# A change to a kernel

A Trainium2 kernel in raw Bass. Each change is traced through the code before it is run; then its result is given, and at the end why.

## The inputs

From the reference program:

~~~python
D_MODEL = 1024
BATCH = 1
SEQ = 256
DEPTH = 2
CHUNK = 64
N_MIXERS = 2
N_LAYERS_A = (DEPTH + 1) // 2
N_LAYERS_B = DEPTH // 2
SGU_BLOCK = 128
SGU_WIDTH = 2 * D_MODEL
SGU_GROUPS = 16
SGU_GROUP_DIM = SGU_WIDTH // SGU_GROUPS
RWKV_HEAD_DIM = 64
RWKV_HEADS = D_MODEL // RWKV_HEAD_DIM
DECAY_LORA = 64
AAA_LORA = 64
MV_LORA = 32
GATE_LORA = 128
FFN_HIDDEN = 4 * D_MODEL
RMS_EPS = 1e-6
LN_EPS = 1e-5
GN_EPS = 64e-5
DEPTH_2 = 1
ATTN_HEADS = 8
HEAD_DIM = 64
ATTN_WIDTH = ATTN_HEADS * HEAD_DIM
Q_BLOCK = 128
POOL_WINDOWS = (2, 4, 8, 16)
POOL_GROUPS = len(POOL_WINDOWS)
POOL_WIDTH = D_MODEL - ATTN_WIDTH
POOL_GROUP_DIM = POOL_WIDTH // POOL_GROUPS
IN_WIDTH = 3 * ATTN_WIDTH + ATTN_HEADS + POOL_WIDTH
N_EXPERT_GROUPS = 4
EXPERTS_PER_GROUP = 8
TOP_K_EXPERT = 2
D_EXPERT = 256
N_MOD = 6
EPS = 1e-6
NEG_INF = -1e30
FGATE_BIAS_INIT = 3.0
_drawn_inputs = setup_inputs
def setup_inputs(seed=0):
    out = dict(first_inputs(seed))
    for name, value in second_inputs(seed + 1).items():
        if name != "x":
            out[name + "_2"] = value
    return out
def setup_inputs(seed=0):
    import zlib
    import numpy as np
    out = dict(_drawn_inputs(seed))
    spreads = {}
    factors = {'sgu_b_in': 4.034,
     'sgu_ln_g': 3.485,
     'sgu_ln_b': 6.029,
     'rwkv_w_lora_a': 8.0,
     'rwkv_w_lora_b': 8.0,
     'rwkv_a0': 3.892,
     'rwkv_k_k': 4.035,
     'rwkv_k_a': 3.482,
     'rwkv_ln_g': 4.721,
     'rwkv_ln_b': 7.67,
     'norm_mix_g_2': 8.0,
     'norm_ffn_g_2': 4.723,
     'norm_final_g_2': 8.534,
     'b_fgate_2': 37.508,
     'pool_scale_2': 2.828,
     'b_router_group_2': 8.0,
     'b_router_expert_2': 8.0}
    for name, (base, spread) in spreads.items():
        noise = np.random.default_rng([zlib.crc32(name.encode()), seed]).standard_normal(out[name].shape)
        drawn = base * np.exp(spread * noise) if base else spread * noise
        out[name] = __import__('jax').numpy.asarray(drawn.astype(out[name].dtype))
    for name, factor in factors.items():
        out[name] = (out[name] * factor).astype(out[name].dtype)
    return out
~~~

## The kernel

This version passes the check below. Parts that the changes do not touch are left out, as marked.

~~~python
from contextlib import ExitStack
import numpy as np
import concourse.bass as bass
from concourse import mybir
F32 = mybir.dt.float32
F32R = mybir.dt.float32r
ALU = mybir.AluOpType
ACT = mybir.ActivationFunctionType
AX = mybir.AxisListType
P = 128
SEQ, D = 256, 1024
TT = SEQ // P
KT = D // P
SGU = 2 * D
SG = SGU // P
FFN = 4 * D
# ... lines 17 to 34 left out
RING = 4
AHEAD = 3
SLOT = 2048
# ... lines 38 to 58 left out
def shape_constants():
    c = np.zeros((P, NCST), np.float32)
# ... lines 61 to 84 left out
def pool_matrices():
    out = np.zeros((PG, SEQ, SEQ), np.float32)
# ... lines 87 to 92 left out
def attention_constants():
    t, s = np.arange(P)[:, None], np.arange(P)[None, :]
    diag = np.where(s <= t, 0.0, NEG)
    mask = np.concatenate([diag, np.zeros((P, P)), diag], 1)
    cum = (np.arange(SEQ)[:, None] <= np.arange(SEQ)[None, :]) * 1.0
    cum = cum.reshape(TT, P, SEQ).transpose(1, 0, 2).reshape(P, TT * SEQ)
    rows = np.zeros((P, 2 + AH))
# ... lines 100 to 110 left out
def build(nc, a, out):
    with ExitStack() as ctx:
        sems = {}
        def sem(name):
            if name not in sems:
                sems[name] = ctx.enter_context(nc.semaphore(name))
            return sems[name]
# ... lines 118 to 125 left out
        whi = [sb(f"whi{i}", SLOT, F32R) for i in range(RING)]
        wlo = [sb(f"wlo{i}", SLOT, F32R) for i in range(RING)]
# ... lines 128 to 136 left out
        zeros, zero_cols = zeros_bf[:, :], zeros_bf[:, 0:1].to_broadcast([P, 512])
# ... lines 138 to 166 left out
        HhT, HlT = tiles(Hh[:, :]), tiles(Hl[:, :])
# ... lines 168 to 200 left out
        def quarter(q):
            return slice(8 * (q // 2) + q % 2, 8 * (q // 2) + 8, 2)
# ... lines 203 to 267 left out
        ps = ctx.enter_context(nc.psum_tensor("ps", [P, 8, 512], F32))
        x_part, acc_done = sem("x_part"), sem("acc_done")
        ACC_BEFORE = {"sgu_out": 0, "ffn0": 3, "rwkv_o": 27, "ffn1": 30, "out2": 54}
# ... lines 271 to 277 left out
        hi_done, lo_done, used = sem("hi_done"), sem("lo_done"), sem("pieces_done")
        def piece(ring, n, k):
            return ring[n % RING][:, :].rearrange("p (k n) -> p k n", k=k)
# ... lines 281 to 288 left out
        def _(sp):
            def load(n, src, i=None, k=KT, per=0):
# ... lines 291 to 294 left out
                sp.dma_start(piece(raw, n, k), src).then_inc(raw_in[n % RING], 16)
# ... lines 296 to 308 left out
            def ffn_loads(layer, n):
                with sp.Fori(0, FFN // 512) as i:
# ... lines 311 to 353 left out
            for b in range(4):
                for j in range(3):
# ... lines 356 to 358 left out
                    else:
                        sp.wait_ge(used, PIECES - RING + n % RING + 1)
                    expert_part(j, b, b)
            with sp.Fori(0, EXPERTS // 4 - 1) as i:
# ... lines 363 to 378 left out
        def _(pool):
            def lo(n, i=None):
                pool.wait_ge(hi_done, n + 1 if i is None else i * RING + (n + 1))
                pool.tensor_tensor(wlo[n % RING][:, :], raw[n % RING][:, :],
                                   whi[n % RING][:, :].bitcast(F32), ALU.subtract).then_inc(lo_done, 1)
# ... lines 384 to 386 left out
            with pool.Fori(1, FIRST["rwkv_o"] // RING) as i:
                for n in range(RING):
                    lo(n, i)
            pool.wait_ge(used, FIRST["rwkv_o"])
# ... lines 391 to 402 left out
            with pool.Fori(FIRST["rwkv_o"] // RING, PIECES // RING) as i:
# ... lines 404 to 406 left out
        def _(act):
            def hi(n, i=0, per=0):
                if isinstance(i, int):
# ... lines 410 to 413 left out
                    if n >= RING:
                        act.wait_ge(used, n - RING + 1)
                else:
                    act.wait_ge(raw_in[n % RING], i * (16 * per // RING) + 16 * (n // RING + 1))
                    act.wait_ge(used, i * per + (n - RING + 1))
                act.activation(whi[n % RING][:, :], raw[n % RING][:, :], ACT.Copy).then_inc(hi_done, 1)
            def squares(m, version):
                for t in range(TT):
                    if version == 0:
                        act.wait_ge(sem(f"x_in{t}"), 16)
                        act.wait_ge(sem("zeros"), 1)
# ... lines 425 to 440 left out
                        ins.then_inc(sem("norm_hi"), 1)
            act.wait_ge(sem("zeros"), 1)
# ... lines 443 to 449 left out
            gains(0, HhT, lambda j: colv("norm_mix0", j))
# ... lines 451 to 463 left out
            for c in range(8):
                act.wait_ge(used, FIRST["sgu_u"] + c + 1)
# ... lines 466 to 473 left out
            def gate_hi(q):
                act.wait_ge(sem("gate_prod"), q + 1)
                if q >= 2:
                    act.wait_ge(used, FIRST["sgu_out"] + q - 1)
# ... lines 478 to 485 left out
            def ffn(layer, n):
                m = 1 if layer == 0 else 3
                squares(m, m)
                gains(m, HhT, lambda j: colv(f"norm_ffn{layer}", j))
# ... lines 490 to 502 left out
                def step(i):
                    for j in range(4):
                        if j < 2:
                            act.wait_ge(used, i * 4 + (n + j + 1))
                            r = slot(4)[:, 512 * j:512 * (j + 1)]
                            act.activation(r, ps[:, 4 + j, :], ACT.Relu).then_inc(sem("ffn_relu"), 1)
                            act.wait_ge(sem("ffn_relu"), i * 2 + (16 * layer + j + 1))
                            act.activation(Fh[:, 512 * j:512 * (j + 1)], r, ACT.Square).then_inc(sem("ffn_hi"), 1)
                        hi(n + j + AHEAD, i, per=4)
                with act.Fori(0, FFN // 512 - 1) as i:
                    step(i)
                step(FFN // 512 - 1)
            def rwkv():
# ... lines 516 to 531 left out
                def copies(name, dst):
                    for c in range(4):
                        act.wait_ge(used, FIRST[name] + c + 1)
# ... lines 535 to 557 left out
                for step, (name, t, first) in enumerate(MATRIX_STEPS):
                    if name == "M":
                        continue
                    act.wait_ge(sem("mat_mm"), step + 1)
                    if name == "B":
                        act.wait_ge(sem("mat_done"), step + 1)
# ... lines 564 to 573 left out
                def by_heads(q):
                    return slice(8 * (q % 2), 8 * (q % 2 + 1))
# ... lines 576 to 616 left out
            def gates_and_mixer():
# ... lines 618 to 638 left out
                gains(4, HhT, lambda j: gain2[:, j:j + 1], lambda j: modcol[:, j:j + 1])
                act.wait_ge(sem("gate_mm"), 9)
                act.dma_start(slot(7), a["pool_matrices"]).then_inc(sem("pool_in"), 16)
                for c in range(8):
                    act.wait_ge(used, FIRST["in2"] + c + 1)
# ... lines 644 to 667 left out
            def moe():
# ... lines 669 to 681 left out
                def copy_picked(buf, part, bank):
                    for f in range(2):
                        k = 2 * part + f
                        ins = act.activation(picked[buf][:, k, :], ps[:, bank, QUAD * f:QUAD * (f + 1)],
# ... lines 686 to 707 left out
                with act.Fori(0, EXPERTS // 8) as i:
# ... lines 709 to 711 left out
                with act.If(more > 0):
                    with act.Fori(EXPERTS // 8, (EXPERTS + EXTRA) // 8) as i:
# ... lines 714 to 720 left out
        def _(dve):
# ... lines 722 to 735 left out
            def lows(m, gain):
                for j in range(KT):
                    dve.wait_ge(sem("norm_hi"), 4 * m + j // 2 + 1)
                    dve.scalar_tensor_tensor(HlT[:, j, :], ps[:, 4 + j // 2, 256 * (j % 2):256 * (j % 2 + 1)], gain(j),
                                             HhT[:, j, :].bitcast(F32), ALU.mult, ALU.subtract
                                             ).then_inc(sem("norm_h"), 1)
            def add_to_x(name, last):
                before = ACC_BEFORE[name] + (21 if name in ("ffn0", "ffn1") else 0)
                for b in range(4):
                    if b < 3:
                        dve.wait_ge(acc_done, before + b + 1)
                    else:
                        dve.wait_ge(used, last)
                    dve.tensor_tensor(part(b), ps[:, b, :], part(b), ALU.add).then_inc(x_part, 1)
            do(dve.memset(eps, EPS))
            dve.memset(zeros, 0.0).then_inc(sem("zeros"), 1)
# ... lines 752 to 754 left out
            dve.tensor_tensor(wlo[0][:, :], raw[0][:, :], whi[0][:, :].bitcast(F32), ALU.subtract).then_inc(lo_done, 1)
# ... lines 756 to 760 left out
            for c in range(4):
                dve.wait_ge(used, FIRST["sgu_v"] + 2 * c + 2)
# ... lines 763 to 805 left out
            def gate_low(q):
                at = slice(512 * (q % 2), 512 * (q % 2) + 512)
# ... lines 808 to 816 left out
            def ffn(layer):
# ... lines 818 to 833 left out
                def ada(i, j):
                    section, buf = macc[:, SLOT * j:SLOT * (j + 1)], slot(8 + j)
                    dve.wait_ge(sem(f"ada_in{j}"), i * 16 + 16)
                    if isinstance(i, int):
# ... lines 838 to 842 left out
                def step(i):
                    for j in range(2):
                        squared(i, j)
                        if layer == 1:
                            ada(i, j)
                    if layer == 1:
                        ada(i, 2)
                step(0)
                with dve.Fori(1, FFN // 512) as i:
                    step(i)
# ... lines 853 to 858 left out
            def split(src, ready):
                for q in range(4):
                    both = slice(2 * q, 2 * q + 2)
                    do(dve.tensor_copy(HhT[:, both, :], src[:, both, :]))
                    settle()
                    dve.tensor_tensor(HlT[:, both, :], src[:, both, :], HhT[:, both, :].bitcast(F32),
# ... lines 865 to 867 left out
            def rwkv():
                scales(2)
                for j in range(KT):
                    dve.wait_ge(sem("norm_hi"), 4 * 2 + j // 2 + 1)
# ... lines 872 to 901 left out
                dve.wait_ge(used, FIRST["rwkv_r"])
# ... lines 903 to 921 left out
                dve.wait_ge(used, FIRST["rwkv_v"])
# ... lines 923 to 948 left out
                for step in range(4):
                    name, t, first = MATRIX_STEPS[step]
                    dve.wait_ge(sem("mat_mm"), step + 1)
# ... lines 952 to 977 left out
                def packed(bank, lv):
                    return ps[:, bank, 0:8 * CH // 2].rearrange("p (h b s) -> p h b s", h=8, s=2 ** lv)
# ... lines 980 to 1027 left out
                def state(c, bank):
                    dve.wait_ge(sem("H_mm"), c + 1)
                    decay = wend.rearrange("p (j c) -> p j c", c=NCH)[:, :, c:c + 1].to_broadcast([P, KT, HD])
                    dve.tensor_tensor(r_Z[:, (c + 1) % 2, :, :], ps[:, bank, :].rearrange("p (j v) -> p j v", j=KT), decay,
                                      ALU.mult).then_inc(sem("Z"), 1)
                def carry(c, banks):
                    dve.wait_ge(sem("GR_mm"), c)
                    for half, bank in enumerate(banks):
                        js = slice(4 * half, 4 * half + 4)
                        rt = r_rt[:, js, CH * c:CH * (c + 1)]
                        src = ps[:, bank, :].rearrange("p (j w s) -> p j w s", j=4, w=2)
# ... lines 1039 to 1050 left out
                for b in range(4):
                    group = slice(8 * b, 8 * (b + 1))
# ... lines 1053 to 1096 left out
            def gated_add(m, done, before, last):
                tmp = tiles(slot(7 if m else 4), 4)
                for b in range(4):
                    if m == 0 and b < 3:
                        dve.wait_ge(acc_done, before + b + 1)
# ... lines 1102 to 1107 left out
            def mixer2():
# ... lines 1109 to 1119 left out
                for j in range(KT):
                    dve.wait_ge(sem("norm_hi"), 4 * 4 + j // 2 + 1)
# ... lines 1122 to 1124 left out
                    dve.tensor_tensor(HlT[:, j, :], r_h[:, j, :], HhT[:, j, :].bitcast(F32), ALU.subtract
                                      ).then_inc(sem("norm_h"), 1)
# ... lines 1127 to 1206 left out
                gated_add(0, used, ACC_BEFORE["out2"], PIECES)
            def moe():
# ... lines 1209 to 1221 left out
                def step(*args, **kw):
                    do(dve.tensor_tensor(*args, **kw))
                    settle()
                def first_max(dst, src, top_value, n):
                    desc = cc("descending", 8 - n, n).unsqueeze(1).to_broadcast([P, TT, n])
                    step(dst, src, spread(top_value, n), ALU.is_equal)
                    step(dst, dst, desc, ALU.mult)
                    do(dve.tensor_reduce(rank, dst, AX.X, ALU.max))
                    settle()
                    step(dst, dst, spread(rank, n), ALU.is_equal)
                dve.wait_ge(sem("ro_mm"), 1)
                step(logits, ps[:, 6, 0:72].rearrange("p (t n) -> p t n", t=TT),
# ... lines 1234 to 1238 left out
                step(prod, le, gone.unsqueeze(3).to_broadcast([P, TT, NG, NE]), ALU.mult)
# ... lines 1240 to 1259 left out
                step(w1, w1, top, ALU.mult)
                step(w2, w1, e2, ALU.mult)
# ... lines 1262 to 1302 left out
                step(beyond, beyond, per_token(first), ALU.mult)
                step(at_slot, at_slot, per_token(base), ALU.add)
                step(at_slot, at_slot, beyond, ALU.add)
                step(sel1, sel1, at_slot, ALU.mult)
                step(sel2, sel2, at_slot, ALU.mult)
# ... lines 1308 to 1334 left out
                def two_quads(i):
                    for q in range(2):
                        for pr in range(2):
# ... lines 1338 to 1351 left out
                                dve.tensor_scalar(Grs[1 - q][:, :], Gw[1 - q], 0.0, None, ALU.is_gt
                                                  ).then_inc(sem("one_hot"), 1)
                                dve.wait_ge(sem("slots12"), i * 2 + (q + 1))
                            dve.wait_ge(sem("e_silu"), i * 4 + (m + 1))
                            dve.tensor_tensor(e_hid, ps[:, 6, DE:2 * DE].rearrange("p (f k) -> p k f", k=2), e_silu,
                                              ALU.mult).then_inc(sem("e_hid"), 1)
                            if pr == 0:
                                dve.wait_ge(sem("scatter_tp"), i * 2 + (q + 1))
                                dve.tensor_scalar(scatter[q][:, :], ps[:, 7, :], 0.0, None, ALU.is_gt)
                                dve.tensor_reduce(wslot[:, q, :], ps[:, 7, :].rearrange("p (b n) -> p b n", b=2), AX.X,
                                                  ALU.add).then_inc(sem("scatter_copied"), 1)
                            dve.wait_ge(sem("hidT_mm"), i * 4 + (m + 1))
                            dve.tensor_copy(e_hidT, ps[:, 6, 0:DE].rearrange("p (k s) -> p k s", k=2)
                                            ).then_inc(sem("e_hidT"), 1)
                            dve.wait_ge(sem("Y_hi"), i * 4 + (m + 1))
                            for half in range(2):
                                h = slice(512 * half, 512 * (half + 1))
                                ins = dve.scalar_tensor_tensor(Yl[:, h], ps[:, 4 + half, :], wslot[:, q, pr:pr + 1],
                                                               Yh[:, h].bitcast(F32), ALU.mult, ALU.subtract)
                            ins.then_inc(sem("Y_lo"), 1)
                settle()
                with dve.Fori(0, EXPERTS // 8) as i:
                    two_quads(i)
                dve.wait_ge(sem("moe_index"), 1)
                more = dve.value_load(moe_index[0:1, EXTRA:EXTRA + 1], min_val=0, max_val=EXTRA)
                with dve.If(more > 0):
                    with dve.Fori(EXPERTS // 8, (EXPERTS + EXTRA) // 8) as i:
                        two_quads(i)
                gated_add(1, sem("moe_done"), 0, 0)
                dve.wait_ge(sem("fin_in"), 32)
                for t in range(TT):
                    dve.wait_ge(sem("norm_std"), TT * nth("g") + t - 1)
                    do(dve.reciprocal(rstd[:, t:t + 1], std[:, t:t + 1]))
                    settle()
                    dve.scalar_tensor_tensor(Xv[:, t, :], Xv[:, t, :], rstd[:, t:t + 1], finrow, ALU.mult, ALU.mult
                                             ).then_inc(sem("out_ready"), 1)
            def transposed_split(name, dh, dl):
                for q in range(4):
                    dve.wait_ge(sem(f"{name}_tp"), q + 1)
                    both = slice(2 * q, 2 * q + 2)
                    src = ps[:, 4 + q, :].rearrange("p (f t) -> p f t", f=2)
                    do(dve.tensor_copy(dh[:, both, :], src))
                    settle()
                    dve.tensor_tensor(dl[:, both, :], src, dh[:, both, :].bitcast(F32),
                                      ALU.subtract).then_inc(sem(f"{name}_T"), 1)
            ffn(0)
            rwkv()
            ffn(1)
            mixer2()
            moe()
        @block.tensor
        def _(pe):
            def mm3(o, sh, sl, mh, ml, start, stop):
                pe.matmul(o, sh, mh, start=start, stop=False, skip_group_check=True)
                pe.matmul(o, sh, ml, start=False, stop=False, skip_group_check=True)
                return pe.matmul(o, sl, mh, start=False, stop=stop, skip_group_check=True)
            def have(n, i=None, per=0):
                pe.wait_ge(lo_done, n + 1 if i is None else i * per + (n + 1))
                return n
            def feature_tiles(n, bank, xh, xl, wait_k=None):
                wh, wl = piece(whi, n, KT), piece(wlo, n, KT)
                for f in range(2):
                    for k in range(KT):
                        if wait_k and f == 0:
                            wait_k(k)
                        c = slice(P * f, P * (f + 1))
# ... lines 1418 to 1427 stand in the diff
                        ins = mm3(ps[:, bank + t, :], xh[:, 4 * half + k, c], xl[:, 4 * half + k, c],
                                  wh[:, k, :], wl[:, k, :], half == 0 and k == 0, half == 1 and k == 3)
                return ins
            def accumulate(n, xh, xl, first, last, mark=False):
                wh, wl = piece(whi, n, 2), piece(wlo, n, 2)
                for t in range(TT):
                    for half in range(2):
                        for k in range(2):
                            c = slice(P * t, P * (t + 1))
                            w = slice(512 * half, 512 * (half + 1))
                            ins = mm3(ps[:, 2 * t + half, :], xh[:, k, c], xl[:, k, c], wh[:, k, w], wl[:, k, w],
                                      first and k == 0, last and k == 1)
                        if 2 * t + half == 3:
                            ins.then_inc(used, 1)
                        elif mark:
                            ins.then_inc(acc_done, 1)
            def norm(m):
                x = scaled_x if m == 4 else Xv
                order = "p (j k) -> p k j" if m == 5 else "p (k j) -> p k j"
                for t in range(TT):
                    pe.wait_ge(sem("norm_xn"), TT * m + t + 1)
                    for j in range(KT):
                        ins = pe.matmul(ps[:, 4 + j // 2, 256 * (j % 2) + P * t:256 * (j % 2) + P * (t + 1)],
                                        x[:, t, :].rearrange(order, k=KT)[:, j, :], tiles(diag[:, :], TT)[:, t, :],
                                        start=True, stop=True)
# ... lines 1453 to 1459 stand in the diff
                n = have(FIRST["sgu_v"] + c)
                if c >= 4 and c % 2 == 0:
                    pe.wait_ge(sem("v_biased"), c // 2 - 1)
                token_tiles(n, 2 * (c // 2 % 2), HhT, HlT, c % 2, h_ready if c < 2 else None).then_inc(used, 1)
            for c in range(8):
                n = have(FIRST["sgu_u"] + c)
                if c >= 4:
                    pe.wait_ge(sem("u_gelu"), c - 3)
                feature_tiles(n, 4 + c % 4, HhT, HlT).then_inc(used, 1)
                if c == 0:
                    pe.wait_ge(sem("ws_masked"), 1)
                    pe.wait_ge(sem("v_biased"), 4)
                    pe.wait_ge(sem("cst_in"), 16)
                    for q in range(4):
                        ins = pe.matmul(ps[:, q, :], cc("ones"), slot(10)[:, 512 * q:512 * (q + 1)], start=True, stop=True)
                    ins.then_inc(sem("rowsum_mm"), 1)
            v = slot(5, 2).rearrange("p (t d) -> p t d", t=TT)
            def gate(q):
                for g in (2 * q, 2 * q + 1):
                    for t in range(TT):
                        o = ps[:, 4 + q % 4, 256 * (g % 2) + P * t:256 * (g % 2) + P * (t + 1)]
                        ins = pe.matmul(o, v[:, t, P * g:P * (g + 1)], slot(10)[:, P * g:P * (g + 1)],
                                        start=True, stop=True)
                ins.then_inc(sem("gate_mm"), 1)
            pe.wait_ge(sem("v_norm"), TT)
            for q in range(4):
                pe.wait_ge(sem("u_gelu"), 4 + q + 1)
                gate(q)
            pe.wait_ge(sem("gate_b"), 1)
            for q in range(8):
                n = have(FIRST["sgu_out"] + q)
                pe.wait_ge(sem("gate_y"), q + 1)
                at = slice(512 * (q % 2), 512 * (q % 2) + 512)
                accumulate(n, tiles(Ah[:, at], 2), tiles(Al[:, at], 2), q == 0, q == 7, q == 7)
                if q + 4 < 8:
                    gate(q + 4)
            def ffn(layer, base):
                m = 1 if layer == 0 else 3
# ... lines 1498 to 1512 stand in the diff
                        for t in range(TT):
                            ins = pe.transpose(ps[:, 4 + q, 256 * (j % 2) + P * t:256 * (j % 2) + P * (t + 1)],
                                               src[:, t, P * j:P * (j + 1)], ident)
                    ins.then_inc(sem(f"{name}_tp"), 1)
            def fp32_k(o, w, x, k_tiles=KT):
                for k in range(k_tiles):
                    ins = pe.matmul(o, w[:, k, :], x[:, k, :], start=k == 0, stop=k == k_tiles - 1)
                return ins
            def rwkv():
                norm(2)
                pe.wait_ge(sem("lora_in"), 80)
                pe.wait_ge(sem("xs"), 1)
                fp32_k(ps[0:64, 0, 0:SEQ], r_la[:, :, 0:64], r_xs).then_inc(sem("lora_mm"), 1)
                pe.wait_ge(sem("xs"), 2)
                fp32_k(ps[64:128, 1, 0:SEQ], r_la[:, :, 64:128], r_xsa).then_inc(sem("lora_mm"), 1)
                pe.wait_ge(sem("xs"), 3)
                fp32_k(ps[:, 2, 0:SEQ], r_la[:, :, 128:256], r_xsg).then_inc(sem("lora_mm"), 1)
                for m, what in enumerate("wa"):
                    rows = slice(64 * m, 64 * (m + 1))
                    pe.wait_ge(sem("lora_mid"), m + 1)
                    for q in range(4):
                        if m:
                            pe.wait_ge(sem("lora_sigmoid"), q + 1)
                        for j in (2 * q, 2 * q + 1):
                            ins = pe.matmul(ps[:, 4 + q, 256 * (j % 2):256 * (j % 2 + 1)],
                                            r_lb[rows, P * j:P * (j + 1)], r_mid[rows, :], start=True, stop=True)
                        ins.then_inc(sem("lora2_mm"), 1)
                def xs_ready(before):
                    return lambda k: pe.wait_ge(sem("xs"), before + k // 2 + 1) if k % 2 == 0 else None
                for c in range(4):
                    n = have(FIRST["rwkv_k"] + c)
                    pe.wait_ge(sem("lora_sigmoid"), 4 + c + 1)
                    feature_tiles(n, 4 + c, HhT, HlT, xs_ready(3) if c == 0 else None).then_inc(used, 1)
                pe.wait_ge(sem("squares_done"), 1)
                for j in range(KT):
                    ins = pe.matmul(ps[0:HEADS, 3, 0:SEQ], cc("head16", 14 - 2 * j, HEADS), r_tmp[:, j, :],
                                    start=j == 0, stop=j == KT - 1)
                ins.then_inc(sem("kk_sum_mm"), 1)
                pe.wait_ge(sem("headrows_in"), 16)
                pe.wait_ge(sem("kk_rinv"), 1)
                for q in range(4):
                    for j in (2 * q, 2 * q + 1):
                        ins = pe.matmul(ps[:, q, 256 * (j % 2):256 * (j % 2 + 1)], r_headrows[:, P * j:P * (j + 1)],
                                        r_norm, start=True, stop=True)
                    ins.then_inc(sem("rinv_mm"), 1)
                for c in range(4):
                    n = have(FIRST["rwkv_r"] + c)
                    pe.wait_ge(sem("rwkv_copied"), c + 1)
                    feature_tiles(n, 4 + c, HhT, HlT, xs_ready(7) if c == 0 else None).then_inc(used, 1)
                for c in range(4):
                    n = have(FIRST["rwkv_v"] + c)
                    pe.wait_ge(sem("rwkv_copied"), 4 + 2 * (c // 2) + 2)
                    token_tiles(n, 4 + 2 * (c // 2), HhT, HlT, c % 2, xs_ready(11) if c < 2 else None).then_inc(used, 1)
                pe.wait_ge(sem("squares_done"), 2)
                for j in range(KT):
                    for t in range(TT):
                        ins = pe.matmul(ps[:, 3, 16 * t + 2 * j:16 * t + 2 * j + 2], r_prod[:, j, P * t:P * (t + 1)],
                                        cc("head2"), start=True, stop=True)
                ins.then_inc(sem("bonus_mm"), 1)
                pe.wait_ge(sem("scaled"), 1)
                def matrix(step):
                    name, t, first = MATRIX_STEPS[step]
                    if step == 1:
                        pe.wait_ge(sem("bonus_copied"), 1)
                        pe.wait_ge(sem("rwkv_copied"), 12)
                    if step == 3:
                        pe.wait_ge(sem("mat_done"), 1)
                        pe.wait_ge(sem("mat_copied"), 2)
                    if step == 4:
                        pe.wait_ge(sem("mat_done"), 3)
                        pe.wait_ge(sem("mat_copied"), 4)
                    if step == 5:
                        pe.wait_ge(sem("mat_copied"), 8)
                    for j in range(KT):
                        for g in range(2):
                            f = slice(HD * g, HD * (g + 1))
                            for c in (2 * t, 2 * t + 1):
                                tok, rows = slice(CH * c, CH * (c + 1)), slice(CH * (c % 2), CH * (c % 2 + 1))
# ... lines 1591 to 1605 left out
                def token_major(src):
                    for q in range(4):
                        def product(bank):
                            for j in range(4 * (q % 2), 4 * (q % 2) + 4):
                                ins = pe.transpose(bank[:, P * (j % 4):P * (j % 4 + 1)],
# ... lines 1611 to 1613 left out
                def gate_features():
                    pe.wait_ge(sem("headrows_in"), 32)
                    pe.wait_ge(sem("g_sigmoid"), 1)
                    for q in range(4):
                        def product(bank):
                            for f in range(2):
                                j = 2 * q + f
                                ins = pe.matmul(bank[:, SEQ * f:SEQ * (f + 1)], r_gb[:, P * j:P * (j + 1)], gsig,
# ... lines 1622 to 1624 left out
                def bonus_features():
                    pe.wait_ge(sem("v_parts"), 4)
                    for q in range(4):
                        def product(bank):
                            for f in range(2):
                                j = 2 * q + f
                                for t in range(TT):
                                    ins = pe.transpose(bank[:, SEQ * f + P * t:SEQ * f + P * (t + 1)],
# ... lines 1633 to 1635 left out
                for step in range(6):
                    matrix(step)
                pe.wait_ge(sem("mat_copied"), 12)
                token_major(r_bt)
                def units(g):
                    for h in range(8 * (g % 2), 8 * (g % 2) + 8):
                        for half in range(2):
                            yield h, slice(CH * half, CH * (half + 1)), slice(CH * (h % 8), CH * (h % 8 + 1))
                def unit_blocks(i):
                    for j in range(KT):
                        for half in range(2):
                            yield 2 * j + i % 2, slice(CH * half, CH * (half + 1)), slice(CH // 2 * j, CH // 2 * (j + 1))
# ... lines 1648 to 1650 left out
                for lv in range(1, 6):
# ... lines 1652 to 1684 left out
                    if lv == 4:
                        pe.wait_ge(sem("mat_masked"), 3)
                        pe.wait_ge(sem("v_parts"), 8)
                        for g in range(4):
                            def product(bank):
                                for h, rows, at in units(g):
                                    ins = pe.matmul(bank[rows, at], r_Aak[rows, g // 2, h, :],
# ... lines 1692 to 1694 left out
                def chunk(c):
                    return c // 2, slice(CH * (c % 2), CH * (c % 2 + 1)), slice(CH * c, CH * (c + 1))
                def head(h):
                    return slice(HD * (h % 2), HD * (h % 2 + 1)), h // 2
# ... lines 1699 to 1713 left out
                def cleared(bank):
                    pe.matmul(ps[:, bank, :], zeros, zero_cols, start=True, stop=False, skip_group_check=True)
                def added(c, bank, last):
                    t, rows, _ = chunk(c)
                    cleared(bank)
                    for h in range(HEADS):
                        f, j = head(h)
                        o = ps[f, bank, HD * j:HD * (j + 1)]
                        pe.matmul(o, r_btm[rows, t, h, :], r_PS[rows, t, h, 1, :], start=False, stop=False,
                                  skip_group_check=True)
                        ins = pe.matmul(o, r_ktm[rows, t, h, :], r_v[rows, t, HD * h:HD * (h + 1)], start=False, stop=last,
                                        skip_group_check=True)
                    return ins
                def carried(c, bank):
# ... lines 1728 to 1730 left out
                    for h in range(HEADS):
                        f, j = head(h)
                        ins = pe.matmul(ps[f, bank, HD * j:HD * (j + 1)], r_GT[f, c, j, :], r_Z[f, c % 2, j, :],
                                        start=False, stop=True, skip_group_check=True)
# ... lines 1735 to 1742 left out
                def outputs(c, banks):
                    t, rows, _ = chunk(c)
                    if c % 2 == 0:
                        for bank in banks:
                            cleared(bank)
                    for h in range(HEADS):
                        o = ps[rows, banks[h % 2], HD * (h // 2):HD * (h // 2 + 1)]
                        pe.matmul(o, r_Arb[rows, t, h, :], r_PS[rows, t, h, 1, :], start=False, stop=False,
                                  skip_group_check=True)
                        ins = pe.matmul(o, r_Ark[rows, t, h, :], r_v[rows, t, HD * h:HD * (h + 1)], start=False,
                                        stop=c == 0, skip_group_check=True)
                    return ins
                def outputs_carried(c, banks):
                    _, rows, tok = chunk(c)
                    pe.wait_ge(sem("Z"), c)
                    pe.wait_ge(sem("GR"), c)
                    pe.wait_ge(sem("scan_part"), c + 2 if c > 1 else 2)
                    for h in range(HEADS):
                        f, j = head(h)
                        ins = pe.matmul(ps[rows, banks[h % 2], HD * j:HD * (j + 1)], r_rt[f, j, tok],
                                        r_Z[f, c % 2, j, :], start=False, stop=True, skip_group_check=True)
                        if c % 2 and h >= HEADS - 2:
                            ins.then_inc(sem("y_mm"), 1)
                pe.wait_ge(sem("PS"), 4)
                added(0, 4, True).then_inc(sem("H_mm"), 1)
                carry(1, (5, 6))
                added(1, 7, False).then_inc(sem("scan_part"), 1)
                pe.wait_ge(sem("PS"), 8)
                carry(2, (0, 1))
                outputs(0, (2, 3))
                outputs(1, (2, 3)).then_inc(sem("scan_part"), 1)
                carried(1, 7)
                t, rows, _ = chunk(3)
                for h in range(HEADS):
                    f, j = head(h)
                    ins = pe.matmul(ps[f, 5, HD * j:HD * (j + 1)], r_PS[rows, t, h, 0, :], r_Arb[rows, t, h, :],
                                    start=True, stop=True)
                ins.then_inc(sem("GR_mm"), 1)
                added(2, 4, False).then_inc(sem("scan_part"), 1)
                outputs_carried(1, (2, 3))
                carried(2, 4)
                outputs(2, (0, 1)).then_inc(sem("scan_part"), 1)
                outputs(3, (0, 1)).then_inc(sem("scan_part"), 1)
                outputs_carried(2, (0, 1))
                outputs_carried(3, (0, 1))
                for q in range(4):
                    if q == 0:
                        pe.wait_ge(sem("y_out"), 4)
                    for j in (2 * q, 2 * q + 1):
                        for t in range(TT):
                            ins = pe.transpose(ps[:, 4 + q, 256 * (j % 2) + P * t:256 * (j % 2) + P * (t + 1)],
                                               r_yn[:, t, P * j:P * (j + 1)], ident)
                    ins.then_inc(sem("rwkv_tp"), 1)
                for c in range(4):
                    n = have(FIRST["rwkv_o"] + c)
                    pe.wait_ge(sem("rwkv_T"), c + 1)
                    accumulate(n, ChT[:, 2 * c:2 * c + 2, :], ClT[:, 2 * c:2 * c + 2, :], c == 0, c == 3, c == 3)
            def mixer2():
                pe.wait_ge(sem("ada_used"), 27)
                ones = cc("ones")
                for j in (*range(2 * KT), *range(3 * KT, 5 * KT)):
                    section, k = j // KT, j % KT
                    rows = macc[:, D * section:D * (section + 1)]
                    rows = rows.rearrange("p (j k) -> p k j" if section >= 3 else "p (k j) -> p k j", k=KT)[:, k, :]
                    ins = pe.matmul(ps[:, 7, j:j + 1], rows, ones[:, 0:1], start=True, stop=True)
                ins.then_inc(sem("ada_mm"), 1)
                pe.wait_ge(sem("modcol"), 1)
                h_ready = norm(4)
                pe.wait_ge(x_part, 4 * 4)
                for b in range(4):
                    at = (2 if b < 2 else 5) * D + 512 * (b % 2)
                    ins = pe.matmul(ps[:, b, :], ones, macc[:, at:at + 512], start=True, stop=True)
                ins.then_inc(sem("gate_mm"), 1)
                def f_gate():
                    pe.wait_ge(sem("small_in"), 48)
                    pe.wait_ge(sem("gates_done"), 1)
                    for t in range(TT):
                        for k in range(KT):
                            ins = pe.matmul(ps[:, 3, AH * t:AH * (t + 1)], r_h[:, k, P * t:P * (t + 1)], w_f[:, k, :],
                                            start=k == 0, stop=k == KT - 1)
                    ins.then_inc(sem("f_mm"), 1)
# ... lines 1824 to 1830 stand in the diff
                    if c == 0:
                        f_gate()
                    if c == 5:
                        pe.wait_ge(sem("f_log"), 1)
                        for b, at in ((3, 0), (2, 16)):
                            for t in range(TT):
                                ins = pe.matmul(ps[0:16, b, 0:SEQ], lf2[:, t, at:at + 16], cum[:, t, :],
                                                start=t == 0, stop=t == TT - 1)
                        ins.then_inc(sem("F_mm"), 1)
                pe.wait_ge(sem("in2_copied"), 8)
                pe.wait_ge(sem("pool_in"), 16)
                def pool_mean(g):
                    for t in range(TT):
                        ins = pe.matmul(ps[:, 4 + g % 2, 0:SEQ], utm[:, t, P * g:P * (g + 1)], poolm[:, t, g, :],
                                        start=t == 0, stop=t == TT - 1)
                    ins.then_inc(sem("pool_mm"), 1)
                def pool_mix(g):
                    pe.wait_ge(sem("pdiff"), g + 1)
                    pe.matmul(ps[:, 6 + g % 2, 0:SEQ], w_pool[:, g, :], pdiff[:, g % 2, :],
                              start=True, stop=True).then_inc(sem("pmix_mm"), 1)
                pool_mean(0)
                pool_mean(1)
                for g in range(PG):
                    if g >= 2:
                        pe.wait_ge(sem("pool_done"), g - 1)
                    pool_mix(g)
                    if g + 2 < PG:
                        pool_mean(g + 2)
                pe.wait_ge(sem("f_log"), 2)
                def scores(h):
                    f, j = slice(HD * (h % 2), HD * (h % 2 + 1)), h // 2
                    if h >= 2:
                        pe.wait_ge(sem("att_max"), h - 1)
                    for o, t, s_ in ((slice(0, P), 0, P), (slice(P, 3 * P), 1, SEQ)):
                        tok = slice(P * t, P * (t + 1))
                        pe.matmul(ps[:, h % 2, o], qT[f, j, tok], kT[f, j, 0:s_], start=True, stop=True)
                    for o, t, s_ in ((slice(0, P), 0, P), (slice(P, 3 * P), 1, SEQ)):
                        tok = slice(P * t, P * (t + 1))
                        ins = pe.matmul(ps[:, 2 + h % 2, o], f_a[:, tok], f_bh[:, h, 0:s_], start=True, stop=True)
                    ins.then_inc(sem("score_mm"), 1)
                pe.wait_ge(sem("pool_done"), PG)
                scores(0)
                scores(1)
                for h in range(AH):
                    pe.wait_ge(sem("prob"), h + 1)
                    if h >= 2:
                        pe.wait_ge(sem("probT"), h - 1)
                    for b in range(3):
                        ins = pe.transpose(ps[:, 4 + h % 2, P * b:P * (b + 1)], prob[:, h % 2, P * b:P * (b + 1)], ident)
                    ins.then_inc(sem("probT_mm"), 1)
                    if h + 2 < AH:
                        scores(h + 2)
                    pe.wait_ge(sem("probT"), h + 1)
                    j, f = h // 2, slice(HD * (h % 2), HD * (h % 2 + 1))
                    if j >= 2:
                        pe.wait_ge(sem("att_done"), j - 1)
                    V = [vtm[:, t, HD * h:HD * (h + 1)] for t in range(TT)]
                    o, pT = ps[f, 6 + j % 2, 0:SEQ], probT[:, h % 2, :]
                    pe.matmul(o[:, 0:P], V[0], pT[:, 0:P], start=True, stop=True)
                    pe.matmul(o[:, P:SEQ], V[0], pT[:, P:2 * P], start=True, stop=False)
                    pe.matmul(o[:, P:SEQ], V[1], pT[:, 2 * P:3 * P], start=False, stop=True).then_inc(sem("av_mm"), 1)
                for c in range(4):
                    n = have(FIRST["out2"] + c)
                    if c < 2:
                        pe.wait_ge(sem("att_done"), 4)
                    accumulate(n, C2hT[:, 2 * c:2 * c + 2, :], C2lT[:, 2 * c:2 * c + 2, :], c == 0, c == 3, c == 3)
            def moe():
                norm(5)
                pe.wait_ge(sem("norm_hi"), 4 * 6)
# ... lines 1900 to 1914 left out
                def gather(buf, part, bank):
                    for f in range(2):
                        k = 2 * part + f
                        n = 0
                        for x in (XhT, XlT):
                            for t in range(TT):
                                ins = pe.matmul(ps[:, bank, QUAD * f:QUAD * (f + 1)], x[:, t, P * k:P * (k + 1)],
# ... lines 1922 to 1924 left out
                def scatter_transposes(buf, bank):
                    for pair in range(2):
                        for t in range(TT):
                            ins = pe.transpose(ps[:, bank, SEQ * pair + P * t:SEQ * pair + P * (t + 1)],
                                               tiles(Gw[buf], TT)[:, t, P * pair:P * (pair + 1)], ident)
                    ins.then_inc(sem("scatter_tp"), 1)
                def scatter_add(buf, pair, finish=False):
                    for t in range(TT):
                        w = scatter[buf][:, SEQ * pair + P * t:SEQ * pair + P * (t + 1)]
                        for half in range(2):
                            h = slice(512 * half, 512 * (half + 1))
                            pe.matmul(ps[:, 2 * t + half, :], w, Yh[:, h], start=False, stop=False,
                                      skip_group_check=True)
                            pe.matmul(ps[:, 2 * t + half, :], w, Yl[:, h], start=False, stop=False,
                                      skip_group_check=True)
                            if finish:
                                pe.matmul(ps[:, 2 * t + half, :], zeros, zero_cols, start=False, stop=True,
                                          skip_group_check=True).then_inc(sem("moe_done"), 1)
# ... lines 1943 to 1945 left out
                for b in range(4):
                    pe.matmul(ps[:, b, :], zeros, zero_cols, start=True, stop=False, skip_group_check=True)
# ... lines 1948 to 1991 left out
                with pe.Fori(0, EXPERTS // 8) as i:
# ... lines 1993 to 1996 left out
                with pe.If(more > 0):
                    with pe.Fori(EXPERTS // 8, (EXPERTS + EXTRA) // 8) as i:
# ... lines 1999 to 2047 left out
~~~

## The check

Each version is built for the chip and then run in the instruction-level simulator with its race detector on. The run must end, and the outputs must be finite and agree with the reference within bounds. A version can fail by a data race, a semaphore race, a deadlock, NaN or inf, wrong values, a read of memory that it has not written, or a refusal by the build. The simulator fills memory that was never written with NaN and refuses most reads of bytes that still belong to an earlier tile.

## Change 1, to the kernel above

~~~diff
--- before.py
+++ after.py
@@ -1418,10 +1418,21 @@
                         ins = mm3(ps[:, bank, 256 * f:256 * (f + 1)], wh[:, k, c], wl[:, k, c],
                                   xh[:, k, :], xl[:, k, :], k == 0, k == KT - 1)
                 return ins
+            def first_tiles(n, bank, xh, xl, wait_k):
+                wh, wl = piece(whi, n, KT), piece(wlo, n, KT)
+                for k in range(KT):
+                    wait_k(k)
+                    if k == 0:
+                        pe.matmul(ps[:, bank, :], zeros, zero_cols, start=True, stop=False, skip_group_check=True)
+                    for f in range(2):
+                        c = slice(P * f, P * (f + 1))
+                        ins = mm3(ps[:, bank, 256 * f:256 * (f + 1)], wh[:, k, c], wl[:, k, c],
+                                  xh[:, k, :], xl[:, k, :], False, k == KT - 1)
+                return ins
             def token_tiles(n, bank, xh, xl, half, wait_k=None):
                 wh, wl = piece(whi, n, 4), piece(wlo, n, 4)
-                for t in range(TT):
-                    for k in range(4):
+                order = [(t, k) for k in range(4) for t in range(TT)] if wait_k else [(t, k) for t in range(TT) for k in range(4)]
+                for t, k in order:
                         if wait_k and t == 0:
                             wait_k(4 * half + k)
                         c = slice(P * t, P * (t + 1))
@@ -1453,7 +1464,7 @@
                         if t == TT - 1 and j % 2:
                             ins.then_inc(sem("norm_tp"), 1)
                 before = KT * sum(v < m for v in (0, 1, 3, 4))
-                return lambda k: pe.wait_ge(sem("norm_h"), before + k + 2) if k % 2 == 0 else None
+                return lambda k: pe.wait_ge(sem("norm_h"), before + k + 1)
             pe.wait_ge(sem("zeros"), 1)
             h_ready = norm(0)
             for c in range(8):
@@ -1498,15 +1509,21 @@
                 h_ready = norm(m)
                 for b in range(4):
                     pe.matmul(ps[:, b, :], zeros, zero_cols, start=True, stop=False, skip_group_check=True)
-                with pe.Fori(0, FFN // 512) as i:
+                def step(i):
                     for j in range(2):
                         n = have(base + j, i, 4)
-                        feature_tiles(n, 4 + j, HhT, HlT, h_ready if j == 0 else None).then_inc(used, 1)
+                        if isinstance(i, int) and j == 0:
+                            first_tiles(n, 4, HhT, HlT, h_ready).then_inc(used, 1)
+                        else:
+                            feature_tiles(n, 4 + j, HhT, HlT).then_inc(used, 1)
                     for j in range(2):
                         n = have(base + 2 + j, i, 4)
                         pe.wait_ge(sem("ffn_hid"), i * 2 + (16 * layer + j + 1))
                         at = slice(512 * j, 512 * (j + 1))
                         accumulate(n, tiles(Fh[:, at], 2), tiles(Fl[:, at], 2), False, False, j == 1)
+                step(0)
+                with pe.Fori(1, FFN // 512) as i:
+                    step(i)
             def transposes(name, src):
                 for q in range(4):
                     for j in (2 * q, 2 * q + 1):
@@ -1824,7 +1841,8 @@
                 for c in range(8):
                     n = have(FIRST["in2"] + c)
                     if c < 4:
-                        feature_tiles(n, 4 + c, HhT, HlT, h_ready if c == 0 else None).then_inc(used, 1)
+                        (first_tiles(n, 4, HhT, HlT, h_ready) if c == 0 else
+                         feature_tiles(n, 4 + c, HhT, HlT)).then_inc(used, 1)
                     else:
                         pe.wait_ge(sem("in2_copied"), 2 * (c // 2) - 2)
                         token_tiles(n, 4 + 2 * (c // 2 % 2), HhT, HlT, c % 2).then_inc(used, 1)
~~~

### Trace

1. The diff, hunk by hunk.
 - New `first_tiles(n, bank, xh, xl, wait_k)`: k outermost, a whole-bank zero matmul at k == 0, then `mm3` into both 256-column halves of the same bank with start False. It touches one PSUM bank, `whi`/`wlo`, `HhT`/`HlT`.
 - `token_tiles`: with `wait_k`, order becomes k outer and t inner; otherwise it is unchanged.
 - `norm(m)`'s returned lambda: was `norm_h >= before + k + 2` at even k, now `before + k + 1` at every k.
 - `ffn`: trip 0 is peeled as `step(0)`, using `first_tiles` on bank 4; `Fori(1, 8)` runs the rest with plain `feature_tiles`.
 - `mixer2`: c == 0 uses `first_tiles` on bank 4 instead of `feature_tiles`.

2. Accumulation flags in `first_tiles`. Question: do two groups in one bank destroy each other when k is outermost? The zero matmul `pe.matmul(ps[:, bank, :], zeros, zero_cols, start=True, ...)` covers 128 partitions and 512 columns, so it clears the bits, writes 0 and sets every bit of the bank. All the `mm3` calls that follow have start False, so at k=0, f=0 and f=1 add onto zero, and up to k=7 each half accumulates separately. The Trainium skill's PSUM page says a start matmul clears bits over the whole 2 KiB bank, and here only one exists, ahead of everything. The final `stop` is set twice, at k == 7 for each half; last_mm has no observable effect by the same page. The arithmetic closes. `zeros` is written by `dve.memset(zeros, 0.0).then_inc(sem("zeros"), 1)`, and PE waits `sem("zeros")` >= 1 before any norm.

3. `token_tiles` reordering. For the sgu_v pieces, c=0 uses `half` 0 and c=1 uses `half` 1, with t = 0, 1 in banks 0 and 1. With k outer the order is (0,0), (1,0), (0,1), (1,1), and so on. Start is `half == 0 and k == 0`, one start in bank 0 and one in bank 1. Separate banks cannot clear each other. The wait is at t == 0, which now precedes t == 1 for the same k, so each k is covered. The body keeps a deeper indentation than the `for`, which is consistent Python; `return ins` stays outside the loop. In rwkv_v, `xs_ready(11)` still waits at k 0, 2 (half 0) and 4, 6 (half 1), before the operands of that pair. That closes.

4. The looser wait as it concerns SBUF operands. `lows` runs for j = 0..7: it waits `norm_hi >= 4*m + j//2 + 1`, writes `HlT[:, j, :]` and increments `norm_h` once. After `before + k + 1`, low parts 0..k are written, and ACT's high parts up to k too, since DVE waited for them. For m=0, before = 0: PE at k=0 waits 1, at k=7 waits 8. Each read of `xh[:, k]`, `xl[:, k]` is covered. The SBUF side closes.

5. The same wait as it concerns PSUM. Question: which bank did the former `+ 2` protect? `norm(m)` writes the transposed x into `ps[:, 4 + j // 2, 256 * (j % 2) + ...]`, so j=0 and j=1 share bank 4. `lows` reads `ps[:, 4 + j // 2, 256 * (j % 2):256 * (j % 2 + 1)]`: j=0 reads bank 4 columns 0..255, j=1 reads bank 4 columns 256..511. In sgu_v the PE targets are banks 0 and 1 for c < 2, so m=0 has no overlap with the reads in bank 4. For c=2,3 the banks are 2 and 3, and bank 4 is first touched in sgu_u, after value 8 has been waited for at c=1, k=7. m=0 closes.

6. m=1, first FFN. before = 8 * 1 = 8 (only v=0 is below 1). The sequence on PE is `norm(1)`, zero matmuls on banks 0..3, `have(base, 0, 4)`, then `first_tiles(n, 4, ...)`. `wait_k(0)` asks `norm_h >= 9`. That value is reached when DVE finishes the low part for j=0. PE then issues the zero matmul on all of bank 4, columns 0..511. DVE's next instruction, j=1, reads bank 4 columns 256..511. Formerly the wait was `norm_h >= 10`, after the j=1 read had finished.

7. Does another wait order them? `have` waits on `lo_done`, raised for weight pieces by the pool from `raw` and `whi`; the piece for `base` does not depend on the norm reads. The wait for k=1 (`norm_h >= 10`) comes after the zero matmul and after six k=0 matmuls, whose f=1 part writes columns 256..511 as well. ACT's read is another matter: `norm_hi` for pair 0 covers j=0 and j=1 and was waited for by DVE before j=0, so ACT is ordered. DVE's j=1 read is not. The FFN call to `lows` sits in left-out lines of the DVE `ffn`, but the count before + k + 1 relies on eight increments for m=1, and `lows` is the printed helper that gives one per j with ps as its source.

8. Is the overlap merely formal? DVE starts j=1 straight after j=0, while PE is released by j=0's increment. Nothing makes PE wait, so the write meets the read in the same bank, same quadrants and same columns. The Trainium skill's PSUM page says a TensorE write and a VectorE read of one bank × quadrant at once is a collision with wrong reads. Even if the columns were disjoint, the bank would be shared. If the read came late it would see zeros, giving a wrong `HlT[:, 1]`.

9. Layer 1 and mixer2. m=3: before = 16, `wait_k(0)` asks 17, and the case is identical. m=4: before = 24, `wait_k(0)` asks 25; `first_tiles(n, 4, ...)` writes bank 4. The printed DVE instruction there subtracts `HhT` from `r_h`; the line forming `r_h` is left out, so whether j=1 reads PSUM after increment 25 stays open. It is not needed for the finding.

10. The peeled FFN loop. `step(0)`: `have(base + j, 0, 4)` gives n + 1; `ffn_hid` waits 16 * layer + j + 1. Trip i=1 gives lo_done base + 5 + j and ffn_hid 2 + ...; trip 7 gives 28 + base + j + 1 and 14 + 16 * layer + j + 1 (16 at layer 0's last). Eight trips total, as before, and `used` rises 4 each. Later trips drop the already satisfied `h_ready` wait. Bank 5 at j=1 of trip 0 follows the k=7 wait, value before + 8, so all norm reads are finished. No deadlock arises: every waited value is reached.

11. Weighing. Flags, reordering and counts hold. The fault is the release of bank 4 after only its first half has been read: `wait_k(0)` at `norm_h >= 9`, then a full-bank zero matmul against DVE's j=1 read, first met in the first FFN. Nothing orders the pair on any schedule, so the race detector should report it ahead of any value comparison; wrong values are the second possibility.

Verdict before the run: it fails with a data race (chance of passing: 4 in 100).

### Result

The version failed with a data race.

~~~text
PsumBankConflict: PSUM bank conflict (core 0): PE WRITE(ps) and the earlier DVE READ(ps) both use PSUM bank 4, partitions 0-31, and nothing orders them: the earlier instruction is DVE instruction #96 and engine PE is only synchronized with DVE instructions through #95.
Prior Instruction I-1716 : DVE TensorScalarPtr wait:S[norm_hi]>=5 out=[dt.float32r@Hl_69_set+256:[[2048, 128], [1, 256]]] in=[dt.float32@ps_set+2304:[[4096, 128], [1, 256]], dt.float32@col_64_set+17:[[260, 128], [1, 1]], dt.float32@Hh_68_set+256:[[2048, 128], [1, 256]]] op0=AluOpType.mult reverse0=False op1=AluOpType.subtract reverse1=False apply_transpose=False is_tensor_scalar_addr=False is_scalar_tensor_tensor=True is_tensor_tensor_scan=False negate_second_output=False  update:S[norm_h]++1
Current Instruction I-3799 :  PE Matmult wait:S[norm_h]>=9 out=[dt.float32@ps_set+2048:[[4096, 128], [1, 512]]] in=[dt.bfloat16@zeros_bf_67_set:[[128, 128], [0, 512]], dt.bfloat16@zeros_bf_67_set:[[128, 128], [1, 128]]] start_tensor_calc=True stop_tensor_calc=False tile_size=(128, 128) tile_position=(0, 0) 
~~~

## Trying a fix

Steps 6 to 8 found it: `norm_h` >= 9 releases PE's zero write of bank 4, while DVE #96, with input `ps_set+2304` and `norm_hi` >= 5, is the j=1 read. The first release must count both reads, in the FFNs and `mixer2`; one wait in `first_tiles` serves all.

~~~diff
--- before.py
+++ after.py
@@ -1422,5 +1422,5 @@
                 wh, wl = piece(whi, n, KT), piece(wlo, n, KT)
                 for k in range(KT):
-                    wait_k(k)
+                    wait_k(max(k, 1))
                     if k == 0:
                         pe.matmul(ps[:, bank, :], zeros, zero_cols, start=True, stop=False, skip_group_check=True)
~~~

The zero write now waits for `norm_h` >= 10, 18 and 26 at m = 1, 3 and 4, the values the old code required before touching bank 4. The k-outer order and the finer waits from k = 2 on remain. No wait exceeds the eight increments per norm. The remaining risk is a left-out reader of bank 5 behind the reordered `token_tiles` of `rwkv_v`, whose second bank is now written earlier; its `rwkv_copied` wait likely covers that. Chance of passing: 87 in 100.

The patched version passed the check.

The pass bears out that the first release must follow the j=1 read; the patched version was not run on a chip. The patch cures the fault and gives up the overlap of the zeroing and the k=0 products with that read. The cause counts "both reads, in the FFNs and `mixer2`", but the line that forms `r_h` is left out, so the `mixer2` part is a guess, as is the forecast's "likely covers that". No hunk was tested alone.

## Why change 1 failed

Before the change, `before + k + 2` at k=0 held PE off the bank until both of its halves had been read.

The deciding rule, that two engines must be ordered per bank and quadrant, comes from the message and from the Trainium skill's PSUM page. That page makes an overlap on trn2 a `PSUM_COLLISION` with wrong reads. Here a late read would also find overwritten data, so a chip would be harmed (not run).

The trace in hindsight. The trace's forecast was right, and step 6 decided it. Step 8 is false in "it would see zeros": PE does not wait again until `wait_k(1)`, and the three k=0, f=1 matmuls may already have added products there, so a late read finds zeros or partial sums. The recounted values 9, 10, 17, 25 and the loop counts to trip 7 hold.

Step 7 leaned on a left-out call to `lows`; the message's TensorScalarPtr settles that. Step 9's doubt about how `r_h` is formed stays open: the failing run stopped at m=1, and the patched version waits for the second increment at m=3 and m=4 as well, so its pass does not show whether `mixer2` needed it.

To carry over. When a consumer's wait is loosened from pairs of tiles to single tiles, check also whether its output bank still holds the next tile's source. Count the semaphore against the last access that another engine makes to that bank in the 32-partition quadrants that the output covers, whatever its columns, and not only against the operand being consumed.
